# A change to a kernel

A Trainium2 kernel in Tile. Each change is traced through the code before it is run; then its result is given, and at the end why.

## The inputs

From the reference program:

~~~python
D_MODEL = 2048
BATCH = 1
SEQ = 256
DEPTH = 1
HEAD_DIM = 128
DIL_GROUPS = ((128, 1), (512, 4), (2048, 16))
HEADS_PER_DIL_GROUP = 4
N_HEADS_A = HEADS_PER_DIL_GROUP * len(DIL_GROUPS)
N_HEADS_B = 4
WIDTH_A = N_HEADS_A * HEAD_DIM
WIDTH_B = N_HEADS_B * HEAD_DIM
A_OUT = HEADS_PER_DIL_GROUP * HEAD_DIM
D_IN = 3 * WIDTH_A + 3 * WIDTH_B + 2 * D_MODEL
D_FF = 5632
CONV_WIDTH = 3
PLE_DIM = 256
BLOCK = 128
RMS_EPS = 1e-6
ALIBI_MAX = 8.0
kernel_name = 'hybrid_dilated_stickbreak_convffn'
_drawn_inputs = setup_inputs
def setup_inputs(seed: int = 0) -> dict:
    key = jax.random.key(seed)
    ks = jax.random.split(key, 20)
    f32 = jnp.float32
    def nrm(k, shape, scale):
        return jax.random.normal(k, shape, f32) * scale
    def gain(k):
        return 1.0 + 0.05 * jax.random.normal(k, (DEPTH, D_MODEL), f32)
    return {
        'x': nrm(ks[0], (BATCH, SEQ, D_MODEL), 1.0),
        'p': nrm(ks[1], (DEPTH, BATCH, SEQ, PLE_DIM), 1.0),
        'g_mix_pre': gain(ks[2]),
        'w_in': nrm(ks[3], (DEPTH, D_MODEL, D_IN), D_MODEL ** -0.5),
        'w_branch_a': nrm(ks[4], (DEPTH, A_OUT, D_MODEL), A_OUT ** -0.5),
        'w_branch_b': nrm(ks[5], (DEPTH, WIDTH_B, D_MODEL), WIDTH_B ** -0.5),
        'w_out': nrm(ks[6], (DEPTH, D_MODEL, D_MODEL), D_MODEL ** -0.5),
        'g_mix_post': gain(ks[7]),
        'g_ffn_pre': gain(ks[8]),
        'w_up': nrm(ks[9], (DEPTH, D_MODEL, 2 * D_FF), D_MODEL ** -0.5),
        'conv_w': nrm(ks[10], (DEPTH, CONV_WIDTH, 2 * D_FF), CONV_WIDTH ** -0.5),
        'conv_b': nrm(ks[11], (DEPTH, 2 * D_FF), 0.01),
        'w_down': nrm(ks[12], (DEPTH, D_FF, D_MODEL), D_FF ** -0.5),
        'g_ffn_post': gain(ks[13]),
        'w_ple_in': nrm(ks[14], (DEPTH, PLE_DIM, D_MODEL), PLE_DIM ** -0.5),
        'w_ple_gate': nrm(ks[15], (DEPTH, D_MODEL, D_MODEL), D_MODEL ** -0.5),
    }
def setup_inputs(seed=0):
    import zlib
    import numpy as np
    out = dict(_drawn_inputs(seed))
    spreads = {}
    factors = {'conv_b': 7.201}
    for name, (base, spread) in spreads.items():
        noise = np.random.default_rng([zlib.crc32(name.encode()), seed]).standard_normal(out[name].shape)
        drawn = base * np.exp(spread * noise) if base else spread * noise
        out[name] = __import__('jax').numpy.asarray(drawn.astype(out[name].dtype))
    for name, factor in factors.items():
        out[name] = (out[name] * factor).astype(out[name].dtype)
    return out
~~~

## The kernel

This version passes the check below. Parts that the changes do not touch are left out, as marked.

~~~python
import math
from contextlib import ExitStack
import concourse.bass as bass
import concourse.tile as tile
from concourse import mybir
from concourse._compat import with_exitstack
F32 = mybir.dt.float32
F32R = mybir.dt.float32r
AF = mybir.ActivationFunctionType
OP = mybir.AluOpType
PSUM = bass.MemoryType.PSUM
T = 256
D = 2048
KT = D // 128
DH = 128
NS = 4
NFF = 44
NQ = 4
QT = NFF // NQ
WA, WB = 12, 4
EPS = 1e-6
LNEXP = "natural_log_exp_and_others"
# ... lines 23 to 25 left out
FIRST = 4
# ... lines 27 to 30 left out
PAIRS = 4
DROWS = 8
DSUM = (0, 3)
SETTLE = dict(even=8, turned=9)
# ... lines 35 to 38 left out
def _plan():
    plan = []
    def add(key, cols, nk, runs=None):
        plan.append((key, cols, runs or [list(range(nk))]))
    def paired(pairs):
        return [(4 * half + c, k) for a, b in pairs for half, k in ((0, a), (1, b), (0, b), (1, a)) for c in range(4)]
    def whole(ks):
        return [(c, k) for k in ks for c in range(8)]
    single = [[k] for k in range(KT)]
    q0 = {"q": (0, 3 * WA), "k": (WA, 3 * WA + WB), "v": (2 * WA, 3 * WA + 2 * WB)}
    def head(kind, s, c):
        return ("w_in", q0[kind][0] + c * NS + s if c < 3 else q0[kind][1] + s)
    for s in range(NS):
        qk = [head(kind, s, c) for kind in "qk" for c in range(4)]
        if s == 0:
            add("first", qk[:HEAD], KT, single)
        for c in range(HEAD if s == 0 else 0, 8):
            add(("qk", s, c), [qk[c]], KT)
        add(("v", s), [head("v", s, c) for c in range(4)], KT, single)
    o = 3 * (WA + WB)
    for j in range(0, KT, 4):
        gates = [[("w_in", o + kind * KT + n) for n in range(j, j + 4)] for kind in range(2)]
        if j == 0:
            add(("ga", j), gates[0], KT, single)
            add(("gb", j), gates[1], KT, single)
        else:
            order = paired([(p, p + 8) for p in range(PAIRS)]) + whole(_plain())
            plan.append((("gates", j), gates[0] + gates[1], order))
        add(("ba", j), [("w_branch_a", n) for n in range(j, j + 4)], NS, single[:NS])
        add(("bb", j), [("w_branch_b", n) for n in range(j, j + 4)], NS, single[:NS])
    add("out", [("w_out", j) for j in range(3)], KT, [list(range(KT - 4))] + single[KT - 4:])
    for j in range(3, KT):
        add(("out", j), [("w_out", j)], KT)
    e = [[("w_ple_in", j) for j in range(c, c + 4)] for c in range(0, KT, 4)]
    for c in range(2):
        add(("e", c), e[c], 2, single[:2])
    up = [("w_up", half * NFF + n) for n in range(NFF) for half in range(2)]
    add("up", up[:FIRST], KT, single)
    for q in range(NQ):
        for n in range(max(FIRST, q * 2 * QT), (q + 1) * 2 * QT):
# ... lines 79 to 94 stand in the diff
    key = group[0]
    if key[0] == "gates" or key[:2] == ("pairs", "pg"):
        return PAIRS
    return DROWS // 2 if key[0] == "pairs" else 0
def _plain():
    return [k for k in range(KT) if k % 8 >= PAIRS]
def _order(group):
    _, cols, runs = group
    if isinstance(runs[0], tuple):
        return runs
    return [(c, k) for run in runs for c in range(len(cols)) for k in run]
@with_exitstack
def hybrid_block_kernel(ctx: ExitStack, tc: tile.TileContext, head, gx, pT, convp, bias, masks, gains, w, out):
    nc = tc.nc
    PE, DVE, ACT = nc.tensor, nc.vector, nc.scalar
    keep = ctx.enter_context(tc.tile_pool(name="keep", bufs=1))
    wraw = ctx.enter_context(tc.tile_pool(name="wraw", bufs=NRAW))
    wsp = ctx.enter_context(tc.tile_pool(name="wsp", bufs=NSPL))
    tmp = ctx.enter_context(tc.tile_pool(name="tmp", bufs=1))
    ctx.enter_context(tc.manual_schedule())
    def f(ap):
        return ap.bitcast(F32)
    def scope(name, **kw):
# ... lines 118 to 128 stand in the diff
                i, r = len(stream), len(stream) - 2 * len(sums_of)
                stream += [r, None, None, r + 1]
                sums_of[i] = i + 3
                if g[0][0] == "pairs" and p in DSUM:
                    early_sums.append(i)
        used += len(_order(g))
    while len(stream) < used // 8 + 2 * len(sums_of):
        stream.append(len(stream) - 2 * len(sums_of))
    NI = len(stream)
    sums = {i + 1 + n: (i, n) for i in sums_of for n in range(2)}
# ... lines 139 to 146 stand in the diff
            r = stream[sums[i][0]] if sums[i][1] else None
        gone.append(gone[-1] if r is None or i in sums_of else r + 1)
    assert place[NE] == NE
    raw, hi, lo = {}, {}, {}
    at = {"load": 0, "high": 0, "low": 0, "block": 0, "look": 0, "grow": 0, "hold": False}
    def load(i, a=0, b=1024):
        if i in half_raw:
            b = 512
        if i not in raw:
            raw[i] = wraw.tile([128, 1024], F32, name="raw")
        nc.sync.dma_start(raw[i][:, a:b], w[stream[i] - NE][:, a:b])
    first_block, lent = 0, []
    for g in _plan():
        if g[0][0] == "e":
            assert first_block % 8 == 0
            lent.append(place[first_block // 8])
        first_block += len(_order(g))
    def lend(half, acts):
        for n, i in enumerate(lent[2 * half:2 * half + 2]):
            k = KT // 2 + 4 * n
            hi[i], lo[i] = (acts[:, k + j:k + j + 2].rearrange("p a b -> p (a b)") for j in (0, 2))
    def reach(i):
        room = int(at["look"]) + 1
        while i < NI and (room > 0 or i in lent):
            room -= i not in lent
            i += 1
        return i - 1
    def high(i, a=0, b=1024, src=None):
        if i not in hi:
            hi[i] = wsp.tile([128, 1024], F32R, name="hi")
            lo[i] = wsp.tile([128, 1024], F32R, name="lo")
        if i in sums:
            for n, x in enumerate(weight_sums(i)):
                ACT.activation(hi[i][:, n * 512:(n + 1) * 512], x, AF.Copy)
            return
        if i in part:
            b = 512
        ACT.activation(hi[i][:, a:b], raw[i][:, a:b] if src is None else src, AF.Copy)
    def weight_sums(i):
        a, n = sums[i]
        w0, w1 = raw[a], raw[sums_of[a]]
        if i not in raw:
            if n == 0 or a in by_dma:
                x = mps["mp"].tile([128, 2, 512], F32, name="wsum", tag="wsum")
# ... lines 191 to 202 left out
    def add_ahead(*ms):
        for m in ms:
            if m < len(gate_sums):
                k = (4, 12, 0, 8)[m % PAIRS]
                sum_to(gate_sums[m], gh[:, G + k * T:G + (k + 4) * T])
    def sum_to(i, to):
        nc.sync.dma_start(to, w[stream[i] - NE])
        for c in (0, 512):
            nc.gpsimd.dma_start(to[:, c:c + 512], w[stream[i] + 1 - NE][:, 512:], accum_op=OP.add)
        raw[i + 1] = [to[:, :512], to[:, 512:]]
    def sum_early(start=False):
        if early_sums and (start or len(early_sums) != len(DSUM)):
            sum_to(early_sums.pop(0), mps["mp"].tile([128, 1024], F32, name="tsum", tag="tsum"))
    def low(i, a=0, b=1024, src=None):
        if i in sums:
            for n, x in enumerate(raw[i]):
                to = slice(n * 512, (n + 1) * 512)
                DVE.tensor_tensor(lo[i][:, to], x, f(hi[i][:, to]), OP.subtract)
            if sums[i][1] and sums[i][0] in gate_sums:
                add_ahead(gate_sums.index(sums[i][0]) + PAIRS)
            elif sums[i][1] and sums[i][0] in by_dma:
                sum_early()
            return
        if i in part:
            b = 512
        DVE.tensor_tensor(lo[i][:, a:b], raw[i][:, a:b] if src is None else src, f(hi[i][:, a:b]), OP.subtract)
    waiting, jobs, mps = [], [], {}
    def defer(*stages):
        waiting.append(list(stages))
    def due():
        if waiting:
            jobs.append(waiting.pop(0))
# ... lines 235 to 237 left out
    def lows(upto):
# ... lines 239 to 241 left out
        while at["load"] in place and at["load"] < gone[at["low"]] + NRAW:
            load(place[at["load"]])
            at["load"] += 1
    def tick(i):
# ... lines 246 to 248 left out
        before = at["high"]
        upto = -1 if at["hold"] else reach(i)
# ... lines 251 to 257 left out
        if not at["hold"]:
            lows(max(before, min(i + 2, at["high"])))
# ... lines 260 to 268 left out
    def block(n=1):
        b = at["block"]
        at["block"] = b + n
# ... lines 272 to 275 left out
    def item():
        h, l = block(8)
        return [(h[:, n:n + 512], l[:, n:n + 512]) for n in (0, 512)]
    plan = iter(_plan())
    def group(key):
        g = next(plan)
        assert g[0] == key, (g[0], key)
        k0, k1 = g[2][0][0], g[2][-1][-1]
        return [(c, k - k0, k == k0, k == k1) for c, k in _order(g)]
    def mul(ps, rhs, first, last, turned=False):
        wh, wl = block()
        if turned:
            PE.matmul(ps[:, :T], wl, rhs[:, :T], start=False, stop=False, skip_group_check=True)
        PE.matmul(ps, wh, rhs, start=first, stop=last, skip_group_check=True)
        if not turned:
            PE.matmul(ps[:, :T], wl, rhs[:, :T], start=False, stop=last, skip_group_check=True)
    held = []
    def mul_first(pss, c, rhs, first=True, late=0):
        ps, (wh, wl) = pss[c], block()
        PE.matmul(ps[:, :T], wh, rhs[:, :T], start=first, stop=False, skip_group_check=True)
        PE.matmul(ps[:, :T], wl, rhs[:, :T], start=False, stop=False, skip_group_check=True)
        held.append((ps, wh, rhs))
        while c == len(pss) - 1 and len(held) > late:
            ps, wh, rhs = held.pop(0)
            PE.matmul(ps[:, T:], wh, rhs[:, T:], start=False, stop=False, skip_group_check=True)
    def mul1(ps, rhs, first, last):
        wh, wl = block()
        PE.matmul(ps, wh, rhs[:, :T], start=first, stop=False, skip_group_check=True)
        PE.matmul(ps, wh, rhs[:, T:], start=False, stop=False, skip_group_check=True)
        PE.matmul(ps, wl, rhs[:, :T], start=False, stop=last, skip_group_check=True)
    def mul3(ps, rhs, first=False):
        wh, wl = block()
        for n, (out, w, x) in enumerate(((ps[:, :T], wh, rhs[:, :T]), (ps[:, :T], wl, rhs[:, :T]),
# ... lines 309 to 311 left out
    def bank():
        pool, bufs = banks["of"][banks["n"] % len(banks["of"])]
        banks["n"] += 1
        return pool.tile([128, 2 * T], F32, name="mm", bufs=bufs)
    def mm(key, src, fn=mul, ps=None, even=0, turned=None, mid=None):
        ps = bank() if ps is None else ps
        for n, (_, k, first, last) in enumerate(group(key)):
            if mid and n in mid:
                mid[n]()
            if fn is mul1 or n < even:
                mul1(ps[:, :T], src[:, k], first, last and fn is mul1)
            else:
                mul(ps, src[:, k], first, last, n == turned)
        return ps
    def both(ps, then):
        t1 = []
        def act():
            t1.append(tmp.tile([128, T], F32, name="t1", bufs=2))
# ... lines 330 to 334 left out
    def temp(name="s", bufs=4):
        return tmp.tile([128, T], F32, name=name, bufs=bufs)
# ... lines 337 to 354 left out
    def usplit(dst, k, src, gn=None, low=True):
# ... lines 356 to 358 left out
    def ulow(dst, k, src, gn=None):
        if gn is None:
            DVE.tensor_tensor(dst[:, k, T:], src, f(dst[:, k, :T]), OP.subtract)
        else:
            DVE.scalar_tensor_tensor(dst[:, k, T:], src, gn, f(dst[:, k, :T]), op0=OP.mult, op1=OP.subtract)
    def square(src):
        s2 = temp("t", 3)
        ACT.activation(s2, src, AF.Square)
        return s2
    def squares(src, k):
        if k < 2:
            return lambda: ACT.activation(sq[:, k], src[:, k], AF.Square), None
        s2 = []
        return (lambda: s2.append(square(src[:, k])),
                lambda: DVE.tensor_tensor(sq[:, k % 2], sq[:, k % 2], s2[0], OP.add))
    def squares2(src, ks):
        s2 = []
        def act():
            for k in ks:
                s2.append(sq if k == 0 else tmp.tile([128, 2, T], F32, name="s2", bufs=2))
                ACT.activation(s2[-1], src[:, k:k + 2], AF.Square)
        def dve():
            for k, t in zip(ks, s2):
# ... lines 382 to 384 left out
    def rstd(ps):
        ln = tmp.tile([128, T], F32, name="ln")
        ACT.activation(ln, ps[:, :T], AF.Ln, scale=1.0 / D, bias=epsb)
        ms = tmp.tile([128, T], F32, name="ms")
        DVE.tensor_scalar(ms, ps[:, :T], 1.0 / D, EPS, op0=OP.mult, op1=OP.add)
        y = tmp.tile([128, T], F32, name="y")
# ... lines 391 to 394 left out
    def halves():
        sp = tmp.tile([128, 2 * T], F32R, name="sp", tag="s2", bufs=2)
        DVE.tensor_tensor(sq[:, 0], sq[:, 0], sq[:, 1], OP.add)
        ACT.activation(sp[:, :T], sq[:, 0], AF.Copy)
        DVE.tensor_tensor(sp[:, T:], sq[:, 0], f(sp[:, :T]), OP.subtract)
# ... lines 400 to 404 left out
    Rq = tmp.tile([128, T], F32, name="Rq", tag="ms")
    H = T // 2
    Q, K, V, biases = {}, {}, {}, {}
    ACT.preload_act_table_set(LNEXP)
# ... lines 409 to 437 left out
    pm1 = ctx.enter_context(tc.tile_pool(name="pm1", bufs=1, space=PSUM))
    pat_sc, pat = scope("pat", space=PSUM)
    banks["of"] = [(pm1, 4)]
    pss = [bank() for _ in range(4)]
    wide = pat.tile([128, 1024], F32, name="S")
    pss += [wide[:, :512], wide[:, 512:], pat.tile([128, 512], F32, name="po")]
# ... lines 444 to 449 left out
    for k in range(EARLY):
# ... lines 451 to 456 left out
        for n, (i, a, b, src) in enumerate(pieces(k)):
# ... lines 458 to 474 left out
    for c, k, first, last in todo:
        if c == 0:
            if k == EARLY:
                at["grow"] = 0.5
                defer(*[squares2(h, (j, j + 2)) for j in range(EARLY, KT, 4)])
# ... lines 480 to 487 left out
        if first:
            w0.append(block())
            if c == HEAD - 1:
                for ps, (wh, _) in zip(pss, w0):
                    PE.matmul(ps[:, :T], wh, u[:, k, :T], start=True, stop=False, skip_group_check=True)
                for ps, (_, wl) in zip(pss, w0):
                    PE.matmul(ps[:, :T], wl, u[:, k, :T], start=False, stop=False, skip_group_check=True)
                for ps, (wh, _) in zip(pss, w0):
                    PE.matmul(ps[:, T:], wh, u[:, k, T:], start=False, stop=False, skip_group_check=True)
        else:
            mul(pss[c], u[:, k], first, last, (c, k) == (1, 1))
# ... lines 499 to 506 left out
    def qk_evac(s, c, ps):
# ... lines 508 to 513 left out
        def split(lo):
# ... lines 515 to 517 left out
            if lo:
                DVE.tensor_tensor(to[1], x, f(to[0]), OP.subtract)
            else:
                ACT.activation(to[0], x, AF.Copy)
        defer(both(ps, then), (lambda: split(False), lambda: split(True)))
# ... lines 523 to 526 left out
    for c, ps in enumerate(pss):
# ... lines 528 to 530 left out
    qk_evac(0, HEAD, mm(("qk", 0, HEAD), u, ps=pat.tile([128, 512], F32, name="z")))
    defer((lambda: ACT.activation(tri, mk[:, 3], AF.Copy), None))
# ... lines 533 to 537 left out
    ACT.preload_act_table_set("exp_and_others")
    def v_units(s):
# ... lines 540 to 542 left out
        assert next(plan)[0] == ("v", s)
        for kt in range(KT):
            wh, wl = block(4)
# ... lines 546 to 556 left out
        DVE.scalar_tensor_tensor(V[s][0][:, 1], pv[0], Rc[:, 0:1], f(V[s][0][:, 0]), op0=OP.mult, op1=OP.subtract)
    def three(ps, w, x, first, last):
        for n, (i, j) in enumerate(((0, 0), (0, 1), (1, 0))):
            PE.matmul(ps, w[i], x[j], start=first and n == 0, stop=last and n == 2, skip_group_check=True)
    def attention(s):
        (q, qs), (k, ks) = Q[s], K[s]
        def part(x, gi, a, b):
            p, _, o = split_at(x, gi)
            return [(qs if x == "q" else ks)[:, i, o + a - p:o + b - p] for i in range(2)]
        bi = biases[s]
        P = []
        for t in range(2):
            n = 128 * (t + 1)
            ps = pat.tile([128, 1024], F32, name="S")
            for gi in range(3):
# ... lines 572 to 574 left out
                else:
                    three(to, part("q", gi, H, T), part("k", gi, 0, T), first, True)
            e = ab.tile([128, 3 * n], F32, name=f"e{t}")
            P.append(e)
# ... lines 579 to 585 left out
        ps = pat.tile([128, 512], F32, name="z")
        three(ps[:, :256], part("k", 3, 0, H), part("q", 3, 0, T), True, True)
# ... lines 588 to 599 left out
        DVE.tensor_tensor(l2[:, 1], l1, f(l2[:, 0]), OP.subtract)
        yield
        z2 = []
        def sums():
# ... lines 604 to 608 left out
            DVE.tensor_tensor(z, z, ps[:, :384], OP.subtract)
# ... lines 610 to 612 left out
            z2.append(ab.tile([128, 2, T], F32R, name="z2", tag="l2"))
            ACT.activation(z2[0][:, 0], z[:, :T], AF.Copy)
            DVE.tensor_tensor(z2[0][:, 1], z[:, :T], f(z2[0][:, 0]), OP.subtract)
            yield
        pt = [ab.tile([128, 2, 768], F32R, name="pt0"), ab.tile([128, 384], F32, name="pt1")]
        def turned(*kbs):
            for kb in kbs:
# ... lines 620 to 627 left out
                if kb == 0:
                    DVE.tensor_tensor(pt[0][:, 1], ps[:, :3 * w], f(pt[0][:, 0]), OP.subtract)
# ... lines 630 to 646 left out
    def att_step():
        while stages:
            try:
                next(stages[0])
# ... lines 651 to 653 left out
    for s in range(NS):
        if s == 2:
            nc.sync.dma_start(gh[:, :G + EARLY * T], gx[:, :G + EARLY * T])
        for c in range(8 if s else 0):
            ps = mm(("qk", s, c), u, turned=TURNED.get(("qk", s, c)))
# ... lines 659 to 663 left out
        stages.append(attention(s))
# ... lines 665 to 668 left out
    for k in range(2):
        nc.sync.dma_start(pt[k], pT[:, k])
        defer((None, None), (None, None), (lambda k=k: usplit(pTs, k, pt[k], low=False), lambda k=k: ulow(pTs, k, pt[k])))
    def by_token(key, ps, src, at=()):
        assert next(plan)[0] == key
        nk = src.shape[1]
        for k in range(nk):
            wh, wl = block(4)
# ... lines 677 to 683 left out
    def gate(kind, ps):
        o = mp.tile([128, 2, 4 * 128], F32, name=kind, bufs=1 + (kind == "gb"))
        defer((lambda: [ACT.activation(o[:, t], ps[t], AF.Sigmoid, scale=Rc[:, t:t + 1]) for t in range(2)], None))
        return o
    def times(o, ps, then=None):
# ... lines 689 to 692 left out
        defer((None, dve))
    def turn_merged(j, o):
        ps = [bank() for _ in range(2)]
# ... lines 696 to 699 left out
        def part(low):
            for n in range(2):
                x, to = ps[n].rearrange("p (a b) -> p a b", a=2), mg[:, j + 2 * n:j + 2 * n + 2]
                if low:
                    DVE.tensor_tensor(to[:, :, T:], x, f(to[:, :, :T]), OP.subtract)
                else:
                    ACT.activation(to[:, :, :T], x, AF.Copy)
        defer((lambda: part(False), lambda: part(True)))
    idt = tmp.tile([128, 128], F32, name="idt", tag="ga", bufs=3)
    ACT.activation(idt, ident, AF.Copy)
    spare = [("s", 4), ("s", 4), ("s", 4), ("s", 4), ("gb", LATE + 1), ("gb", LATE + 1), ("gb", LATE + 1),
             ("ga", LATE + 1), ("ga", LATE + 1), ("t1", 2), ("t1", 2),
             ("ln", 1), ("ms", 1), ("t", 3), ("t", 3),
             ("s2", 2), ("s2", 2), ("y", 1)]
    A22, S1, S2, S3, S4 = range(5)
    comb, halves_of = [], []
    def combine(p):
        ks, y = (p, p + 8), []
        def act():
            y.append(mp.tile([128, 6, 128], F32, name="comb"))
            for n, k in enumerate(ks):
                ACT.activation(y[0][:, 5 - n], h[:, k, :H], AF.Copy, scale=gain(0, k))
        def dve():
            x = y[0]
            DVE.scalar_tensor_tensor(x[:, S3], h[:, ks[0], H:], gain(0, ks[0]), rho, op0=OP.mult, op1=OP.mult)
            DVE.scalar_tensor_tensor(x[:, A22], h[:, ks[1], H:], gain(0, ks[1]), rho, op0=OP.mult, op1=OP.mult)
            DVE.tensor_tensor(x[:, S1], x[:, S3], x[:, A22], OP.subtract)
            DVE.tensor_tensor(x[:, S2], x[:, S1], x[:, 5], OP.subtract)
            DVE.tensor_tensor(x[:, S3], x[:, 5], x[:, S3], OP.subtract)
            DVE.tensor_tensor(x[:, S4], x[:, S2], x[:, S4], OP.add)
            p == PAIRS - 1 and add_ahead(*range(2, PAIRS))
        def split(low):
            for n in range(5):
                if not low:
                    if not halves_of:
                        tag, bufs = spare.pop(0)
                        x = tmp.tile([128, 2, 1 + (tag == "s2"), 128], F32R, name="sp", tag=tag, bufs=bufs)
                        halves_of.extend(x[:, :, i] for i in range(x.shape[2]))
                    comb[p].append(halves_of.pop(0))
                    ACT.activation(comb[p][n][:, 0], y[0][:, n], AF.Copy)
                else:
                    DVE.tensor_tensor(comb[p][n][:, 1], y[0][:, n], f(comb[p][n][:, 0]), OP.subtract)
        comb.append([])
        defer((act, dve), (lambda: split(False), lambda: split(True)))
    def three_wide(ps, x, w, first=False, last=False):
        for n, (i, j) in enumerate(((0, 0), (0, 1), (1, 0))):
            PE.matmul(ps, x[i], w[j], start=first and n == 0, stop=last and n == 2, skip_group_check=True)
    def gate_groups(j, merged):
        assert next(plan)[0] == ("gates", j)
# ... lines 749 to 752 left out
        for p in range(PAIRS):
            c = [[x[:, 0], x[:, 1]] for x in comb[p]]
            first, last = p == 0, p == PAIRS - 1
            w11, w22 = item()
            three_wide(P1, tokens(p, 0), w11, first, last)
            if last:
                ga = mp.tile([128, 2, 512], F32, name="ga")
                ACT.activation(ga[:, 0], P1, AF.Copy, scale=Rc[:, 0:1])
            three_wide(P3, c[S4], w22, first)
            q, t3 = item()
            three_wide(P5, c[S1], q, first, last)
            three_wide(P7, c[S3], t3, first, last)
            t2, t4 = item()
            three_wide(P6, c[S2], t2, first, last)
            three_wide(P4, c[A22], t4, first, last)
            w21, _ = item()
            three_wide(P2, tokens(p + 8, 0), w21, first)
        gb = mp.tile([128, 2, 512], F32, name="gb", bufs=2)
        r = [Rc[:, t:t + 1] for t in range(2)]
        def add_to(to, ps, t, x, op=OP.add):
            DVE.scalar_tensor_tensor(to, ps, r[t], x, op0=OP.mult, op1=op)
        def sums_dve():
# ... lines 775 to 777 left out
            for n in range(2):
                add_to(gb[:, n], P5, 0, gb[:, n], OP.subtract)
        defer((None, sums_dve))
        c = {(0, 0): P2, (0, 1): P3, (1, 0): bank(), (1, 1): bank()}
        ks = _plain()
        for k in ks:
            w2 = item()
            for t in range(2):
                for n in range(2):
                    three_wide(c[t, n], tokens(k, t), w2[n], t == 1 and k == ks[0], k == ks[-1])
            if k == ks[4]:
                turn_merged(*merged)
        def ends():
            for n, o in enumerate((ga, gb)):
                for t in range(2):
                    add_to(o[:, t], c[t, n], t, o[:, t])
        defer((None, ends), (lambda: [ACT.activation(o, o, AF.Sigmoid) for o in (ga, gb)], None))
        return ga, gb
    merged = None
    for j in range(0, KT, 4):
        if j:
            ga, gb = gate_groups(j, merged)
        else:
            for kind in ("ga", "gb"):
# ... lines 802 to 804 left out
                if kind == "ga":
# ... lines 806 to 816 left out
                    rho = tmp.tile([128, H], F32, name="rho", tag="y")
                    DVE.reciprocal(rho, R[:, :H])
                    DVE.tensor_tensor(rho, rho, R[:, H:], OP.mult)
                    for p in range(PAIRS):
# ... lines 821 to 824 left out
        for kind, src in (("ba", yT[:, :NS]), ("bb", yT[:, NS:])):
# ... lines 826 to 833 left out
    u2 = keep.tile([128, KT, 2 * T], F32R, name="u2", tag="u")
    lend(0, u2)
    ACT.preload_act_table_set(LNEXP)
    mix = keep.tile([128, KT, T], F32, name="mix", tag="acc")
    def several(key, n, src, turned=(), even=0, at=None, mid=None):
        pss = [bank() for _ in range(n)]
        for i, (c, k, first, last) in enumerate(group(key)):
            if i == at:
                mid()
            if i < even:
                mul3(pss[c], src[:, k], first)
            else:
                mul(pss[c], src[:, k], first, last, i in turned)
        return pss
    def out_evac(j, ps):
        defer(both(ps, lambda sum_to: sum_to(mix[:, j])), squares(mix, j), scaled(mix, j, 1))
    def scaled(src, j, gi):
        return lambda: ACT.activation(src[:, j], src[:, j], AF.Copy, scale=gain(gi, j)), None
    def square_sum(last):
        DVE.tensor_tensor(sq[:, 0], sq[:, 0], sq[:, 1], OP.add)
        s2 = square(last)
        DVE.tensor_tensor(sq[:, 0], sq[:, 0], s2, OP.add)
    for j, ps in enumerate(several("out", 3, mg, (9, 14), 8, 12, lambda: turn_merged(*merged))):
        out_evac(j, ps)
    for j in range(3, KT - 1):
        if j < 7:
            inputs(4 * j - 12, 4 * j - 8)
        out_evac(j, mm(("out", j), mg))
    ps = mm(("out", KT - 1), mg, mul1)
# ... lines 863 to 867 left out
    fp_sc, fp = scope("fp")
    def e_cols(half, after):
        pse, n = [], 0
        for c in range(2):
            assert next(plan)[0] == ("e", 2 * half + c)
            pse += [bank() for _ in range(2)]
            for k in range(2):
                wh, wl = block(4)
                for t in range(2):
                    three_wide(pse[2 * c + t], cut(pTs, k, t), (wh, wl), k == 0, k == 1)
                    n += 1
                    after(n)
        return pse
    def cut(src, k, t):
        return [src[:, k, i * T + t * H:i * T + (t + 1) * H] for i in range(2)]
    def turn(edst, src, dst):
        at["hold"] = True
# ... lines 885 to 887 left out
        pss = [bank() for _ in range(FIRST)]
        gn = [gain(2, k) for k in range(KT)]
        ts = {}
        def scale(n, a=0, b=2):
            if a == 0:
                ts[n] = tmp.tile([128, 2, T], F32, name="ts", tag="s2", bufs=2)
# ... lines 894 to 897 left out
        def add(n, a=0, b=2):
            k = 2 * n
            if b - a == 1:
                DVE.tensor_tensor(h[:, k + a], h[:, k + a], ts[n][:, a], OP.add)
            else:
                DVE.tensor_tensor(h[:, k:k + 2], h[:, k:k + 2], ts[n], OP.add)
            for k in range(k + a, k + b):
                usplit(dst, k, h[:, k], gn[k], low=False)
# ... lines 906 to 925 left out
        for c, k, first, last in group("up"):
# ... lines 927 to 938 left out
            if k < SINGLE:
                mul_first(pss, c, dst[:, k], first, FIRST if k < SINGLE - 1 else 0)
                continue
            mul(pss[c], dst[:, k], first, last, (c, k) == (1, SINGLE))
        at["hold"], at["look"], at["grow"] = False, 2, 1
        return pss
    hx = fp.tile([128, 2, D], F32, name="hx")
    idf = fp.tile([128, 128], F32, name="idf")
    ACT.activation(idf, idt, AF.Copy)
    mps["mp"] = fp
    pss = turn(hx[:, :, :D // 2], mix, u2)
    dram = ctx.enter_context(tc.tile_pool(name="dram", bufs=1, space=bass.MemoryType.DRAM))
# ... lines 951 to 954 left out
    ft = fp.tile([128, QT, 2 * T], F32R, name="ft", tag="ft")
    cpad = fp.tile([128, 4, T + 2], F32, name="cpad", tag="cpad")
    DVE.memset(cpad[:, :, 0:2], 0.0)
    conv = {}
    def parts(n, k1, k2):
        y = []
        def sums():
            y.append(tmp.tile([128, 4, H], F32, name="y4", tag="s2", bufs=2))
            DVE.tensor_tensor(y[0][:, 0], k1[:, H:], k2[:, H:], OP.subtract)
            DVE.tensor_tensor(y[0][:, 1], y[0][:, 0], k1[:, :H], OP.subtract)
            DVE.tensor_tensor(y[0][:, 2], k1[:, :H], k1[:, H:], OP.subtract)
            DVE.tensor_tensor(y[0][:, 3], y[0][:, 1], k2[:, :H], OP.add)
        def high():
            ACT.activation(mixed[:, n, 0], y[0], AF.Copy)
        def low():
            DVE.tensor_tensor(mixed[:, n, 1], y[0], f(mixed[:, n, 0]), OP.subtract)
        return sums, high, low
    def up_evac(n, ps):
        c = cpad[:, n % 4]
        y = conv[n] = tmp.tile([128, T], F32, name=f"cv{n % 2}", tag=("ga", "gb")[n % 2], bufs=LATE + 1)
        t = n // 2 % QT
        a = conv[n - n % 2]
        act_sum, dve_sum = both(ps, lambda sum_to: DVE.tensor_tensor(c[:, 2:], sum_to(temp()), R, OP.mult))
        def act2():
            if n % 2:
                ACT.activation(a, a, AF.Gelu_apprx_tanh)
            ACT.activation(y, c[:, 2:], AF.Identity, scale=cw[:, n, 2:3], bias=cw[:, n, 3:4])
        def dve2():
            DVE.scalar_tensor_tensor(y, c[:, 1:T + 1], cw[:, n, 1:2], y, op0=OP.mult, op1=OP.add)
            DVE.scalar_tensor_tensor(y, c[:, 0:T], cw[:, n, 0:1], y, op0=OP.mult, op1=OP.add)
            if n % 2:
                DVE.tensor_tensor(a, a, y, OP.mult)
        st = [(act_sum, dve_sum), (act2, dve2)]
        if n % 2:
            paired = t % 2 and t < DROWS
            sums, high, low = parts(t // 2, conv[n - 3], a) if paired else (None, None, None)
            def lower():
                ulow(ft, t, a)
                paired and sums()
            st.append((lambda: usplit(ft, t, a, low=False), lower))
            if paired:
                st.append((high, low))
        defer(*st)
    def home(c0):
        def go():
            pt = [bank() for _ in range(2)]
            for t in range(2):
                for k in range(4):
# ... lines 1003 to 1009 stand in the diff
            first = name not in bk
# ... lines 1011 to 1024 stand in the diff
            w11, w22 = item()
# ... lines 1026 to 1043 stand in the diff
    def join(o, bk):
        tt = DVE.tensor_tensor
        tt(o[0, 1], bk[6], o[0, 0], OP.add)
        tt(o[1, 0], bk[7], o[0, 1], OP.add)
        tt(o[1, 1], bk[5], o[1, 0], OP.subtract)
        tt(o[0, 1], bk[5], o[0, 1], OP.subtract)
# ... lines 1050 to 1066 stand in the diff
        got = []
        for k in range(nk):
            if k == nk - 6 and late:
                late()
            got.append(block(4))
            if k < nk - 2:
                for t in range(2):
                    three_wide(ps[t], cut(src, k, t), got[k], k == 0)
        for t in range(2):
            for k in (nk - 2, nk - 1):
                three_wide(ps[t], cut(src, k, t), got[k], False, k == nk - 1)
    keys = [("up", n) for n in range(2 * NFF)]
    def mid():
        total(bank(), sp)
        ACT.preload_act_table(AF.Gelu_apprx_tanh)
        for n, ps in enumerate(pss):
            up_evac(n, ps)
    at["grow"] = 1
    defer(*[squares2(h, (k, k + 2)) for k in range(0, KT, 4)])
    for n in range(FIRST, FIRST + 2):
        pss.append(mm(keys[n], u2, mid={3: home(8 * (n - FIRST)), 11: home(8 * (n - FIRST) + 4)}))
    flush()
    sp = halves()
    mixed = keep.tile([128, PAIRS, 2, 4, H], F32R, name="mixed", tag="gh")
    sm = tmp.tile([128, 2, 16], F32, name="sm", tag="ln")
    ss, base, ln, ms, y1, rs = sm[:, :, :4], sm[:, :, 4:5], sm[:, :, 5:6], sm[:, :, 6:7], sm[:, :, 7:8], sm[:, :, 8:9]
    def square_to(t, n):
        junk = tmp.tile([128, 512], F32, name="junk", tag="s2", bufs=2)
        ACT.activation(junk, ff[:, t, n * 512:(n + 1) * 512], AF.Square, accum_out=ss[:, t, n:n + 1])
    def weigh(t, n):
        o = ff[:, t, n * 512:(n + 1) * 512]
        DVE.tensor_tensor(o, o, g3[n // 2][:, n % 2 * 512:n % 2 * 512 + 512], OP.mult)
    def squared(ns):
# ... lines 1100 to 1134 stand in the diff
                    if low == (q > 0):
                        if q == 0:
# ... lines 1137 to 1145 stand in the diff
        DVE.scalar_tensor_tensor(ln[:, t], y1[:, t], -0.5, y1[:, t], op0=OP.mult, op1=OP.mult)
        DVE.tensor_tensor(ms[:, t], ms[:, t], ln[:, t], OP.mult)
        DVE.scalar_tensor_tensor(rs[:, t], ms[:, t], 1.5, y1[:, t], op0=OP.add, op1=OP.mult)
    def apply(a, b, ts=range(2)):
        for t in ts:
            DVE.scalar_tensor_tensor(hx[:, t, a:b], ff[:, t, a:b], rs[:, t], hx[:, t, a:b], op0=OP.mult, op1=OP.add)
    DVE.tensor_reduce(base, ss[:, :, :3], axis=mybir.AxisListType.X, op=OP.add)
    DVE.tensor_scalar(base, base, 1.0 / D, EPS, op0=OP.mult, op1=OP.add)
    for t in range(2):
        to = ff[:, t, 3 * 512:]
        DVE.tensor_tensor(to, to, ps[t], OP.add)
        square_to(t, 3)
        ACT.activation(ln[:, t], ss[:, t, 3:4], AF.Ln, scale=1.0 / D, bias=base[:, t])
        ACT.activation(y1[:, t], ln[:, t], AF.Exp, scale=-0.5)
    for t in range(2):
        small(t)
        apply(0, 256, [t])
    ee = fp.tile([128, 2 * D + 3 * 512], F32, name="ee", tag="ft")
    xs = [ee[:, 2 * D + n * 512:2 * D + (n + 1) * 512] for n in range(3)]
    xs.append(fp.tile([128, 512], F32, name="xs", tag="cpad"))
    ee = ee[:, :2 * D].rearrange("p (t c) -> p t c", t=2)
    nc.sync.dma_start(ee[:, :, :D // 2], e0)
    turned = {}
    def turn_back(n):
        turned[n] = bank()
        for k in range(2):
            for t in range(2):
                a = (2 * n + k) * 128
                PE.transpose(turned[n][:, k * T + t * H:k * T + (t + 1) * H], hx[:, t, a:a + 128], idf)
    def high3(n):
        x, to = turned[n].rearrange("p (a b) -> p a b", a=2), u3[:, 2 * n:2 * n + 2]
        ACT.activation(to[:, :, :T], x, AF.Copy)
        if n < PAIRS:
            ACT.activation(xs[n], turned[n], AF.Copy)
    def low3(n):
        x, to = turned[n].rearrange("p (a b) -> p a b", a=2), u3[:, 2 * n:2 * n + 2]
        DVE.tensor_tensor(to[:, :, T:], x, f(to[:, :, :T]), OP.subtract)
    def mixture(n):
        x = xs[n]
        sums, high, low = parts(n, x[:, :T], x[:, T:])
        defer((None, sums), (high, low))
# ... lines 1187 to 1197 left out
    keep_e(1)
    high3(0)
    low3(0)
    high3(1)
    low3(1)
    keep_e(2)
    weigh(0, 3)
    weigh(1, 3)
    sum_early(True)
    apply(512, 1024)
    ps = [bank() for _ in range(2)]
    assert next(plan)[0] == ("pg", 0)
    for k in range(KT):
        n = k // 2 + 2
        if k % 2 == 0 and 1 < k and n - 1 < KT // 2:
            turn_back(n - 1)
            high3(n - 1)
            low3(n - 1)
            k == 2 and keep_e(3)
            k in (2, 6) and apply(128 * (k + 6), 128 * (k + 6) + 512)
        if k % 2 and k < KT - 2:
            ahead()
        w2 = block(4)
        for t in range(2):
            three_wide(ps[t], cut(u3, k, t), w2, k == 0, k == KT - 1)
    at["hold"], at["look"], at["grow"] = False, 2, 1
    ACT.preload_act_table(AF.Sigmoid)
    for n in range(PAIRS):
        mixture(n)
    def finish(spans):
        for t, a, b in spans:
            o = ff[:, t, a:b]
            DVE.tensor_tensor(o, o, ee[:, t, a:b], OP.mult)
            DVE.tensor_tensor(o, o, hx[:, t, a:b], OP.add)
            nc.sync.dma_start(out[:, t, a:b], o)
    def sigmoid(ps, c, ts=range(2)):
        for t in ts:
# ... lines 1235 to 1245 stand in the diff
    ps = [bank() for _ in range(2)]
    four(("pg", 12), ps, u3)
    flush()
    sigmoid(ps, 3, [0])
    finish([(0, 1536, 2048)])
    for a in (1536, 1792):
        ACT.activation(ff[:, 1, a:a + 256], ps[1][:, a - 1536:a - 1536 + 256], AF.Sigmoid)
        finish([(1, a, a + 256)])
    fp_sc.close()
    pm_sc.close()
_OUT = (128, 2, D)
def _arrays(x, p, g_mix_pre, w_in, w_branch_a, w_branch_b, w_out, g_mix_post, g_ffn_pre, w_up, conv_w, conv_b,
            w_down, g_ffn_post, w_ple_in, w_ple_gate):
    import numpy as np
    a = {}
    cols = lambda t: np.ascontiguousarray(t.T.reshape(-1, 128, t.shape[0]).transpose(1, 0, 2))
    a["pT"] = cols(p[0, 0])
    per = lambda v: v.reshape(-1, 128).T
    a["gx"] = np.ascontiguousarray(np.concatenate(
        [per(v[0]) for v in (g_mix_pre, g_mix_post, g_ffn_pre, g_ffn_post)] + [cols(x[0]).reshape(128, -1)], 1))
    a["gains"] = np.ascontiguousarray(np.broadcast_to(g_ffn_post[0], (128, D)))
    pair = lambda v: np.ascontiguousarray(v.reshape(2, NFF, -1).transpose(1, 0, 2).reshape(2 * NFF, -1))
    taps = [pair(conv_w[0, j]) for j in range(3)] + [pair(conv_b[0])]
    a["convp"] = np.ascontiguousarray(np.stack(taps, 0).transpose(2, 1, 0))
    nh = 12
    slopes = np.exp2(-8.0 * np.arange(1, nh + 1, dtype=np.float32) / nh).astype(np.float32)
    dist = np.arange(T)[:, None] - np.arange(T)[None, :]
    bias = np.zeros((NS, 128, 1152), np.float32)
    for s in range(NS):
        parts = []
        for t in range(2):
            for gi, (win, dil) in enumerate(((128, 1), (512, 4), (2048, 16))):
                d = dist[t * 128:(t + 1) * 128, :128 * (t + 1)]
                ok = (d >= 0) & (d <= win) & (d % dil == 0)
                parts.append(np.where(ok, -slopes[gi * NS + s] * d.astype(np.float32), np.float32(NEG)))
        bias[s] = np.concatenate(parts, 1)
    a["bias"] = bias
# ... lines 1283 to 1289 left out
    for n, ((name, c), k) in enumerate(where):
# ... lines 1291 to 1299 left out
_ORDER = ["head", "gx", "pT", "convp", "bias", "masks", "gains", "w"]
# ... lines 1301 to 1313 left out
~~~

## The check

Each version is built for the chip and then run in the instruction-level simulator with its race detector on. The run must end, and the outputs must be finite and agree with the reference within bounds. A version can fail by a data race, a semaphore race, a deadlock, NaN or inf, wrong values, a read of memory that it has not written, or a refusal by the build. The simulator fills memory that was never written with NaN and refuses most reads of bytes that still belong to an earlier tile. Tile gives a tile its slot at its first write; tiles of one tag take their slots in the order in which the code first writes them, while other ready work may be reordered; a deadlock over slots is found when the kernel is built. The race detector takes semaphore waits and drains, with what follows from them, as order. Queue order serves between TensorE's matmuls and transposes, except in the row-tile case below; on another engine it does not order a compute instruction's write after an earlier compute instruction's read, whatever the distance. It also counts as data races, when nothing orders them, two engines on one PSUM bank and 32-partition quadrant, reads included; two matmuls from different row tiles of one tiling mode into one bank and quadrant; and two Pool instructions in which different Q7 cores both read or both write the same 16 partitions, the cores being counted from each operand's start partition. A wait on an engine's compute instruction covers its earlier compute instructions. Most reads of SBUF or PSUM bytes last written under another tensor's name are refused, padding included.

## Change 1, to the kernel above

~~~diff
--- before.py
+++ after.py
@@ -79,16 +79,18 @@
             add(("up", n), [up[n]], KT)
         rows = list(range(q * QT, (q + 1) * QT))
         down = [("w_down", j) for j in range(KT)]
+        add(("down", q, 8), down[8:12], 0, [[r] for r in rows])
+        add("pad", down[:4], 0, [rows[:1]])
         plan.append((("pairs", "down", q), down[:8],
                      paired([(rows[r], rows[r + 1]) for r in range(0, DROWS, 2)]) + whole(rows[DROWS:])))
-        for c in (8, 12):
-            add(("down", q, c), down[c:c + 4], 0, [[r] for r in rows])
+        add(("down", q, 12), down[12:], 0, [[r] for r in rows])
+        add("pad", down[:4], 0, [rows[:1]])
     for c in range(2, 4):
         add(("e", c), e[c], 2, single[:2])
     pg = [("w_ple_gate", j) for j in range(KT)]
     add(("pg", 0), pg[:4], KT, single)
     plan.append((("pairs", "pg"), pg[4:12],
-                 whole(range(2 * PAIRS, KT)) + paired([(2 * p, 2 * p + 1) for p in range(PAIRS)])))
+                 whole(range(8, 12)) + paired([(2 * p, 2 * p + 1) for p in range(PAIRS)]) + whole(range(12, KT))))
     add(("pg", 12), pg[12:], KT, single)
     return plan
 def _pairs(group):
@@ -118,11 +120,13 @@
         st = ExitStack()
         return st, st.enter_context(tc.tile_pool(name=name, bufs=1, reuse_waits="tile", **kw))
     NE = EARLY * HEAD // 8
-    stream, used, sums_of, early_sums = [], 0, {}, []
+    stream, used, sums_of, early_sums, short = [], 0, {}, [], []
     for g in _plan():
+        if g[0] == "pad":
+            short.append(used // 8)
         if _pairs(g):
             assert used % 8 == 0
-            before = KT - 2 * PAIRS if g[0][:2] == ("pairs", "pg") else 0
+            before = 4 if g[0][:2] == ("pairs", "pg") else 0
             while len(stream) < used // 8 + before + 2 * len(sums_of):
                 stream.append(len(stream) - 2 * len(sums_of))
             for p in range(_pairs(g)):
@@ -139,8 +143,10 @@
     part = {b for b in sums_of.values()}
     gate_sums = sorted(sums_of)[:3 * PAIRS]
     by_dma = {*gate_sums, *early_sums}
-    half_raw = {sums_of[i] for i in by_dma}
     place = {r: i for i, r in enumerate(stream) if r is not None}
+    short = {place[r] for r in short}
+    half_raw = {sums_of[i] for i in by_dma} | short
+    part |= short
     gone = [0]
     for i, r in enumerate(stream):
         if i in sums:
@@ -1003,7 +1009,7 @@
                     PE.transpose(pt[t][:, k * 128:(k + 1) * 128], h[:, c0 + k, t * H:(t + 1) * H], idf)
             defer((lambda: [ACT.activation(hx[:, t, c0 * 128:c0 * 128 + 512], pt[t], AF.Copy) for t in range(2)], None))
         return go
-    def strassen(key, src, pairs, plain, first_plain, p1_to):
+    def strassen(key, src, pairs, before, after, p1_to):
         assert next(plan)[0] == key
         bk = {}
         def add(name, x, w, last=False):
@@ -1011,14 +1017,13 @@
             if first:
                 bk[name] = bank()
             three_wide(bk[name], x, w, first, last)
-        def plains(last):
-            for k in plain:
+        def plains(ks):
+            for k in ks:
                 w2 = item()
                 for t in range(2):
                     for n in range(2):
-                        add((t, n), cut(src, k, t), w2[n], last and k == plain[-1])
-        if first_plain:
-            plains(False)
+                        add((t, n), cut(src, k, t), w2[n], k == after[-1])
+        plains(before)
         for p, (k1, k2) in enumerate(pairs):
             last = p == len(pairs) - 1
             s = [[mixed[:, p, i, n] for i in range(2)] for n in range(4)]
@@ -1026,18 +1031,17 @@
             add(1, cut(src, k1, 0), w11, last)
             if last:
                 ACT.activation(p1_to, bk[1], AF.Copy)
-            add((0, 1), s[3], w22, last and first_plain)
+            add((0, 1), s[3], w22)
             q, t3 = item()
             add(5, s[0], q, last)
             add(7, s[2], t3, last)
             t2, t4 = item()
+            add((1, 0), cut(src, k2, 1), t4)
             add(6, s[1], t2, last)
-            add((1, 0), cut(src, k2, 1), t4, last and first_plain)
             w21, _ = item()
-            add((0, 0), cut(src, k2, 0), w21, last and first_plain)
+            add((0, 0), cut(src, k2, 0), w21)
         yield bk
-        if not first_plain:
-            plains(True)
+        plains(after)
         yield bk
     def quarter(c0):
         return {(t, n): ff[:, t, c0 + n * 512:c0 + (n + 1) * 512] for t in range(2) for n in range(2)}
@@ -1050,17 +1054,20 @@
     def join_to(o, bk, x):
         tt = DVE.tensor_tensor
         x2 = tmp.tile([128, 512], F32, name="x2", tag="s2", bufs=2)
+        tt(x2, bk[6], x, OP.add)
         tt(o[0, 0], o[0, 0], x, OP.add)
-        tt(x, bk[6], x, OP.add)
-        tt(x2, bk[7], x, OP.add)
-        tt(o[1, 0], o[1, 0], x2, OP.add)
+        tt(x, bk[7], x2, OP.add)
+        tt(x2, bk[5], x2, OP.subtract)
+        tt(o[1, 0], o[1, 0], x, OP.add)
         tt(x, bk[5], x, OP.subtract)
-        tt(x2, bk[5], x2, OP.subtract)
-        tt(o[0, 1], o[0, 1], x, OP.add)
-        tt(o[1, 1], o[1, 1], x2, OP.add)
+        tt(o[0, 1], o[0, 1], x2, OP.add)
+        tt(o[1, 1], o[1, 1], x, OP.add)
     def ends(o, bk):
         for at in ((0, 0), (0, 1), (1, 0), (1, 1)):
             DVE.tensor_tensor(o[at], o[at], bk[at], OP.add)
+    def pad():
+        assert next(plan)[0] == "pad"
+        at["block"] += 4
     def four(key, ps, src, late=None):
         assert next(plan)[0] == key
         nk = src.shape[1]
@@ -1100,35 +1107,23 @@
         defer((lambda: [square_to(t, n) for n in ns for t in range(2)], lambda: [weigh(t, n) for n in ns for t in range(2)]))
     for q in range(NQ):
         for n in range(max(len(pss), q * 2 * QT), (q + 1) * 2 * QT):
-            ps = mm(keys[n], u2, **dict(SETTLE, mid={3: mid}) if n == len(pss) else {})
+            settle = n in (len(pss), q * 2 * QT)
+            ps = mm(keys[n], u2, **SETTLE if settle else {}, mid={3: mid} if n == len(pss) else None)
             up_evac(n, ps)
         end = q == NQ - 1
         if end:
             u3 = keep.tile([128, KT, 2 * T], F32R, name="u3", tag="u")
             lend(1, u3)
-        o = quarter(0)
-        x = o[0, 0] if q == 0 else tmp.tile([128, 512], F32, name="x1", tag="s2", bufs=2)
-        s = strassen(("pairs", "down", q), ft, [(r, r + 1) for r in range(0, DROWS, 2)], range(DROWS, QT), False, x)
-        bk = next(s)
-        defer((None, (lambda bk=bk, o=o: join(o, bk)) if q == 0 else lambda bk=bk, o=o, x=x: join_to(o, bk, x)))
-        if end:
-            g3 = []
-            for n, name in enumerate(("wsum", "tsum")):
-                g3.append(fp.tile([128, 1024], F32, name="g3", tag=name))
-                nc.sync.dma_start(g3[n], gains[:, n * 1024:(n + 1) * 1024])
-        next(s)
-        defer((None, lambda bk=bk, o=o: ends(o, bk)))
-        if end:
-            ACT.preload_act_table_set(LNEXP)
-            squared(range(2))
-        for c in (2, 3):
+        def plain(c):
             ps = [bank() for _ in range(2)]
             def hold():
                 lows(at["high"])
                 at["hold"] = True
-            four(("down", q, 4 * c), ps, ft, hold if end and c == 3 else None)
-            if end and c == 3:
-                break
+            last = end and c == 3
+            four(("down", q, 4 * c), ps, ft, hold if last else None)
+            pad()
+            if last:
+                return ps
             def evac(low, ps=ps, q=q, c=c):
                 for t in range(2):
                     to = ff[:, t, c * 512:(c + 1) * 512]
@@ -1137,9 +1132,25 @@
                             ACT.activation(to, ps[t], AF.Copy)
                         else:
                             DVE.tensor_tensor(to, to, ps[t], OP.add)
-            defer((lambda evac=evac: evac(False), lambda evac=evac: evac(True)))
-            if end:
-                squared([c])
+            defer((lambda: evac(False), lambda: evac(True)))
+        plain(2)
+        o = quarter(0)
+        x = o[0, 0] if q == 0 else tmp.tile([128, 512], F32, name="x1", tag="s2", bufs=2)
+        s = strassen(("pairs", "down", q), ft, [(r, r + 1) for r in range(0, DROWS, 2)], [], range(DROWS, QT), x)
+        bk = next(s)
+        defer((None, (lambda bk=bk, o=o: join(o, bk)) if q == 0 else lambda bk=bk, o=o, x=x: join_to(o, bk, x)))
+        if end:
+            g3 = []
+            for n, name in enumerate(("wsum", "tsum")):
+                g3.append(fp.tile([128, 1024], F32, name="g3", tag=name))
+                nc.sync.dma_start(g3[n], gains[:, n * 1024:(n + 1) * 1024])
+            ACT.preload_act_table_set(LNEXP)
+            squared([2])
+        next(s)
+        defer((None, lambda bk=bk, o=o: ends(o, bk)))
+        if end:
+            squared(range(2))
+        ps = plain(3)
     flush()
     def small(t):
         DVE.scalar_tensor_tensor(ms[:, t], ss[:, t, 3:4], 1.0 / D, base[:, t], op0=OP.mult, op1=OP.add)
@@ -1235,11 +1246,12 @@
             ACT.activation(ff[:, t, c * 512:(c + 1) * 512], ps[t], AF.Sigmoid)
     defer((lambda ps=ps: sigmoid(ps, 0), lambda: finish([(t, 0, 512) for t in range(2)])))
     o = quarter(512)
-    s = strassen(("pairs", "pg"), u3, [(2 * p, 2 * p + 1) for p in range(PAIRS)], range(2 * PAIRS, KT), True, o[0, 0])
+    s = strassen(("pairs", "pg"), u3, [(2 * p, 2 * p + 1) for p in range(PAIRS)], range(8, 12), range(12, KT),
+                 o[0, 0])
     bk = next(s)
-    join(o, bk)
-    ends(o, bk)
-    next(s, None)
+    defer((None, lambda bk=bk, o=o: join(o, bk)))
+    next(s)
+    defer((None, lambda bk=bk, o=o: ends(o, bk)))
     for t in range(2):
         defer((lambda t=t: ACT.activation(ff[:, t, 512:1536], ff[:, t, 512:1536], AF.Sigmoid),
                lambda t=t: finish([(t, 512, 1536)])))
~~~

### Trace

1. The diff, hunk by hunk.
   - `_plan`: each quarter's down work becomes (8..11), pad, pairs, (12..15), pad. The pg pairs sit between plain k 8..11 and 12..15.
   - Stream: `short` records the raw tile holding each pad; `before` goes from 8 to 4.
   - `half_raw` and `part` gain `short`: half loads, half splits.
   - `strassen`: `before`/`after` replace `first_plain`; stop flags change; `(1,0)` now precedes 6 (PSUM banks).
   - `join_to`: x and x2 swap roles (tag s2). `pad()` skips four blocks.
   - Quarter loop: `SETTLE` for the first up of each quarter, `plain(c)` as a function, `squared` calls reordered.
   - pg tail: join and ends are deferred.

2. Block counts. Four columns by 11 rows is 44 blocks, and the pad adds 4, giving 48, or 6 items. The pairs are 4×16 + 24 = 88, or 11 items. Each up column is 16 blocks. So `assert used % 8 == 0` holds at every pairs group, and `assert first_block % 8 == 0` holds for the e groups. Before the change, two fours of 44 made 88, also aligned. In pg, four plain items (32 blocks) precede the first pair, which matches `before = 4`.

3. Does the key "pad" break key tests? `_pairs` sees `key[0] == "p"` and `key[:2] == "pa"`, so it returns 0. `g[0][0] == "e"` is false for "p". `next(plan)[0] == "pad"` matches the order of calls: `four` then `pad()` inside `plain`, for c = 2 before `strassen` and c = 3 after it. The order agrees with `_plan`.

4. Does `short` name the right tile? At the pad, `used` is 44 past an aligned point, so `used // 8` is the raw tile whose first 4 blocks are row 10 and whose last 4 are the pad. Stream values are raw indices (`len(stream) - 2 * len(sums_of)`), so `place[r]` gives the stream position. `load` then takes columns 0:512, and `high` and `low` clamp `b = 512`. `pad()` moves `at["block"]` past 44..47, and no matmul reads hi/lo 512:1024. Nothing unwritten is read on these lines. The bodies of `block` and `tick` are left out; the skipped blocks do not start an item, so no item start is jumped.

5. `strassen` for down: `plains([])` does nothing. Bank order is 1, (0,1), 5, 7, (1,0), 6, (0,0), then (1,1) from `plains(after)`. That is eight banks, as before. Each name starts with `first` on its own bank, so no start clears another sum. `after[-1]` is row 10, the stop. Products 1, 5, 7, 6 stop at the last pair. For pg, k 8..11 opens (0,0), (0,1), (1,0), (1,1); `k == after[-1]` is false until 15. Operands are unchanged: t4 with (1,0), w21 with (0,0). Weights arrive as w11/w22, q/t3, t2/t4, w21, the order the stream makes.

6. `join_to` arithmetic. Old: o00 += P1; U = P6+P1; V = P7+U; o10 += V; o01 += P5−U; o11 += P5−V. New: x2 = U is formed while x is still P1; o00 += P1; x = V; x2 = P5−U; o10 += V; x = P5−V; o01 += x2; o11 += x. The results are identical. Each instruction has at most one PSUM tensor input, which the Trainium skill's PSUM page requires of VectorE.

7. Is ft complete when `plain(2)` now runs directly after the up columns? The last up (t = 10) defers three stages. `four` holds k = 9 and 10 until all 11 blocks are taken, across six item starts (0, 8, ..., 40). Row 9 was deferred two columns, or four items, earlier. With one job taken and one stage advanced per item, row 10's split is issued at the third start. The drain rate is in left-out lines, but there are three starts to spare. Before, `four` came after 11 items of pairs, so this margin is thinner. Rows 0..7 in `mixed` now have six more items than before.

8. Are the pg mixtures ready? Four two-stage jobs are deferred before `strassen`. Pair p reads `mixed[:, p]` from item 5+4p (counted from 1). One job per item puts mixture p's `low` at item p+2: 2 ≤ 5, 3 ≤ 9, 5 ≤ 17. Half that rate also meets it.

9. Deferred join and ends in pg. `join` is queued before four plain items. `ends` is queued before `four(("pg", 12))`, whose two banks reuse slots of the earlier ones. Can the PE wait for `ends` while `ends` waits for the PE? `ends` needs only matmuls issued earlier, and the DVE work ahead of it is splits a few items ahead, whose slots come from items the PE has finished. The down path already queues `ends` just before a `four` in this shape. The sigmoid over 512:1536 is queued after both, as `squared` was after `ends`. `flush()` follows before the tail.

10. ff 512:1536 receives P1 by `ACT.activation(p1_to, bk[1], AF.Copy)`. Its earlier readers are `apply(512, 1024)` and the k = 2 apply (1024:1536), both issued before `strassen`, so Tile orders the overwrite.

11. g3 and s2. g3 takes tags wsum and tsum after `next(s)`, when quarter 3's pair sums are consumed; `sum_early` stops at two left, until `sum_early(True)`, which follows the last `weigh`. `squared([2])` reads columns finished by `plain(2)`, evacuated 16 items earlier. In s2 the first-write order is x1, x2, then junk: join is queued ahead of `squared([2])`. No loop over two slots appears unless both land in one step, which the queueing of one job at a time argues against.

12. Hold. `late` fires at k = 5 after 20 blocks; the last item start was 16 (item 2 of 0..5). Formerly the group began 4 blocks in, so 24 were gone and item 2 was also the last start. The same items remain to be covered.

13. `SETTLE`: `**SETTLE if settle else {}` parses as one conditional, and `mid=None` is guarded by `if mid`. `mul1` starts only `ps[:, :T]`, but the start clears the whole bank's bits, so n = 8's full-width matmul overwrites `ps[:, T:]`. This follows the zero-region rule of the Trainium skill's PSUM page. n = 9 turned adds normally.

14. Closures: `evac` binds ps, q, c as defaults and is local to each `plain` call, so the deferred lambdas keep their own. `plain(3)` returns ps only in the last quarter, where the tail reads `ps[t]`.

15. Weighing. No certain fault was found. The riskiest new access is `plain(2)` reading ft row 10 soon after its up column, closed by `four` keeping `(nk - 2, nk - 1)` to the end. The remaining doubt is deferred-job timing in lines not printed. The forecast is a pass.

Verdict before the run: it passes the check (chance of passing: 81 in 100).

### Result

The version passed the check.

## Why change 1 passed

A near version read memory that it had not written, or went out of bounds:

~~~text
RuntimeError: Attempt to read data for sbuf tensor hi_13556 (id: 2229) accessed memory that's potentially conflicting with
  - hi_13470 (line 182, id: 2210)
~~~

From that version to this one:

~~~diff
--- before.py
+++ after.py
@@ -127,5 +127,5 @@
         if _pairs(g):
             assert used % 8 == 0
-            before = KT - 2 * PAIRS if g[0][:2] == ("pairs", "pg") else 0
+            before = 4 if g[0][:2] == ("pairs", "pg") else 0
             while len(stream) < used // 8 + before + 2 * len(sums_of):
                 stream.append(len(stream) - 2 * len(sums_of))
~~~

The pg order and the weight stream must agree on where the first pair begins. `_plan` now puts `whole(range(8, 12))` first: 4 rows × 8 blocks = 32 blocks, 4 items. `before = 4` makes the stream insert the first `[r, None, None, r + 1]` after those four.

The near version kept `KT - 2 * PAIRS` = 8. Counting stream positions from the start of that group, the pairs' entries then sit at 8..23. `strassen` takes positions 0..3 as plain, four per pair at 4..19, then plain items at 20..23. Pair 0 would multiply raw weights where sums belong. Position 23 is an `r + 1` item, listed in `part`, so `high` and `low` write only `b = 512` columns. The last plain item reads both halves, `w2[1]` included, and 512:1024 of that `hi` was never written. Likely that is the message's `hi_13556`, whose unwritten bytes still belonged to `hi_13470`; the message names the tiles but not the item. The rule that unwritten bytes of an earlier tile may as a rule not be read is the checker's.

With 4, pairs fill positions 4..19, and each short item meets `w21, _ = item()`, which drops the unwritten half. The new pads are also short, and `pad()` skips theirs.

On a chip. No chip run of this version is shown, and a pass in the simulator leaves that open.

The trace in hindsight. The forecast was right. Step 2 decided it: "which matches `before = 4`"; steps 4 and 5 add the half-written tiles and the weight order. The trace did not follow what a mismatch would read.

Step 7 is false in "`four` came after 11 items of pairs", and step 2 in "= 88, or 11 items": `item()` runs four times for each of 4 pairs plus 3 plain rows, 19 calls; 11 is the count of raw tiles. Step 10 is false in "ff 512:1536 receives P1": `p1_to` is `o[0, 0]` of `quarter(512)`, that is `ff[:, 0, 512:1024]`, whose earlier reader among the two named is `apply(512, 1024)` alone; the order it claims still holds.

Steps 7, 8, 9, 11 and 12 rested partly on the left-out job and `tick` lines. The pass settles them for the simulator: no slot deadlock, and no early read of `ft` or `mixed`.

To carry over. When plain rows are moved around paired ones, recount the items consumed before the first pair and compare with the constant that places the sums in the weight stream; a shift makes a full-width read land on a half-written tile.
